# Gathering the last two expert rows as separate down and up halves, with half-row indices and their own semaphores

A Trainium2 kernel in raw Bass, reviewed for correctness before it was run.

## The reference

~~~python
import math
import jax, jax.numpy as jnp
from jax import lax
import numpy as np
D_MODEL = 1024
BATCH = 1
SEQ = 256
DEPTH = 1
HG_HEADS = 4
HG_KDIM = 128
HG_VDIM = 128
HG_WIDTH = HG_HEADS * HG_KDIM
CHUNK = 32
LRU_WIDTH = 512
LRU_BLOCKS = 8
LRU_BLOCK_DIM = LRU_WIDTH // LRU_BLOCKS
CONV_WIDTH = 4
LRU_C = 8.0
D_MIX = HG_WIDTH + LRU_WIDTH
D_IN = 4 * HG_WIDTH + 2 * LRU_WIDTH
D_FF = -(-8 * D_MODEL // (3 * 256)) * 256
EPS = 1e-6
def rms_norm(x, w):
    xf = x.astype(jnp.float32)
    y = xf * lax.rsqrt(jnp.mean(xf * xf, axis=-1, keepdims=True) + EPS)
    return (y * w.astype(jnp.float32)).astype(x.dtype)
def hgrn2_mix(q, f_logit, i, g, lb, norm_w):
    B, S, _ = q.shape
    out_dtype = q.dtype
    qf = jax.nn.silu(q.astype(jnp.float32))
    f = lb + (1.0 - lb) * jax.nn.sigmoid(f_logit.astype(jnp.float32))
    log_f = jnp.log(f)
    k = 1.0 - f
    v = i.astype(jnp.float32)
    n_chunks = S // CHUNK
    def to_chunks(t, d):
        return t.reshape(B, n_chunks, CHUNK, HG_HEADS, d).transpose(1, 0, 3, 2, 4)
    qc, kc, gc, vc = to_chunks(qf, HG_KDIM), to_chunks(k, HG_KDIM), to_chunks(log_f, HG_KDIM), to_chunks(v, HG_VDIM)
    causal = jnp.tril(jnp.ones((CHUNK, CHUNK), dtype=bool))
    def step(state, xs):
        q_, k_, lg, v_ = xs
        b = jnp.cumsum(lg, axis=-2)
        b_last = b[..., -1:, :]
        q_dec = q_ * jnp.exp(b)
        k_dec = k_ * jnp.exp(-b)
        scores = jnp.where(causal, jnp.einsum('bhtk,bhsk->bhts', q_dec, k_dec), 0.0)
        o = jnp.einsum('bhts,bhsv->bhtv', scores, v_) + jnp.einsum('bhtk,bhkv->bhtv', q_dec, state)
        k_state = k_ * jnp.exp(b_last - b)
        new_state = jnp.exp(b_last)[..., 0, :, None] * state + jnp.einsum('bhsk,bhsv->bhkv', k_state, v_)
        return new_state, o
    state0 = jnp.zeros((B, HG_HEADS, HG_KDIM, HG_VDIM), jnp.float32)
    _, o = lax.scan(step, state0, (qc, kc, gc, vc))
    o = o.transpose(1, 0, 3, 2, 4).reshape(B, S, HG_HEADS, HG_VDIM)
    o = o * lax.rsqrt(jnp.mean(o * o, axis=-1, keepdims=True) + EPS) * norm_w.astype(jnp.float32)
    o = o * jax.nn.silu(g.astype(jnp.float32).reshape(B, S, HG_HEADS, HG_VDIM))
    return o.reshape(B, S, HG_WIDTH).astype(out_dtype)
def rglru_mix(xb, gate_b, conv_w, conv_b, wa, ba, wx, bx, a_param):
    B, S, W = xb.shape
    out_dtype = xb.dtype
    x_pad = jnp.pad(xb, ((0, 0), (CONV_WIDTH - 1, 0), (0, 0)))
    xc = conv_b + sum(x_pad[:, tap:tap + S] * conv_w[tap] for tap in range(CONV_WIDTH))
    xc = xc.astype(jnp.float32)
    xblk = xc.reshape(B, S, LRU_BLOCKS, LRU_BLOCK_DIM)
    r = jax.nn.sigmoid(jnp.einsum('bsnd,nde->bsne', xblk, wa.astype(jnp.float32)).reshape(B, S, W) + ba)
    ig = jax.nn.sigmoid(jnp.einsum('bsnd,nde->bsne', xblk, wx.astype(jnp.float32)).reshape(B, S, W) + bx)
    log_a = -LRU_C * r * jax.nn.softplus(-a_param.astype(jnp.float32))
    a = jnp.exp(log_a)
    b_in = jnp.sqrt(-jnp.expm1(2.0 * log_a)) * (ig * xc)
    def combine(lhs, rhs):
        a1, b1 = lhs
        a2, b2 = rhs
        return a1 * a2, a2 * b1 + b2
    _, h = lax.associative_scan(combine, (a, b_in), axis=1)
    y = h * jax.nn.gelu(gate_b.astype(jnp.float32), approximate=True)
    return y.astype(out_dtype)
def first_inputs(seed: int = 0) -> dict:
    key = jax.random.key(seed)
    ks = jax.random.split(key, 20)
    f32 = jnp.float32
    nrm = lambda k, shape, scale: (jax.random.normal(k, shape, f32) * scale)
    s_lru = jax.random.uniform(ks[12], (DEPTH, LRU_WIDTH), f32, 0.9, 0.999) ** (1.0 / LRU_C)
    return {
        'x': nrm(ks[0], (BATCH, SEQ, D_MODEL), 1.0),
        'mix_norm_w': 1.0 + nrm(ks[1], (DEPTH, D_MODEL), 0.02),
        'w_in': nrm(ks[2], (DEPTH, D_MODEL, D_IN), D_MODEL ** -0.5),
        'hg_lb': nrm(ks[3], (DEPTH + 1, HG_WIDTH), 0.5),
        'hg_norm_w': 1.0 + nrm(ks[4], (DEPTH, HG_VDIM), 0.02),
        'conv_w': nrm(ks[5], (DEPTH, CONV_WIDTH, LRU_WIDTH), CONV_WIDTH ** -0.5),
        'conv_b': nrm(ks[6], (DEPTH, LRU_WIDTH), 0.02),
        'lru_wa': nrm(ks[7], (DEPTH, LRU_BLOCKS, LRU_BLOCK_DIM, LRU_BLOCK_DIM), LRU_BLOCK_DIM ** -0.5),
        'lru_ba': nrm(ks[8], (DEPTH, LRU_WIDTH), 0.02),
        'lru_wx': nrm(ks[9], (DEPTH, LRU_BLOCKS, LRU_BLOCK_DIM, LRU_BLOCK_DIM), LRU_BLOCK_DIM ** -0.5),
        'lru_bx': nrm(ks[10], (DEPTH, LRU_WIDTH), 0.02),
        'lru_a': jnp.log(s_lru) - jnp.log1p(-s_lru),
        'w_out': nrm(ks[11], (DEPTH, D_MIX, D_MODEL), D_MIX ** -0.5),
        'ffn_norm_w': 1.0 + nrm(ks[13], (DEPTH, D_MODEL), 0.02),
        'w_gate_up': nrm(ks[14], (DEPTH, D_MODEL, 2 * D_FF), D_MODEL ** -0.5),
        'w_down': nrm(ks[15], (DEPTH, D_FF, D_MODEL), D_FF ** -0.5),
        'final_norm_w': 1.0 + nrm(ks[16], (D_MODEL,), 0.02),
    }
def first_block(x, mix_norm_w, w_in, hg_lb, hg_norm_w, conv_w, conv_b, lru_wa, lru_ba,
              lru_wx, lru_bx, lru_a, w_out, ffn_norm_w, w_gate_up, w_down, final_norm_w):
    lb_all = jnp.cumsum(jax.nn.softmax(hg_lb.astype(jnp.float32), axis=0), axis=0)
    h = x
    for l in range(DEPTH):
        xn = rms_norm(h, mix_norm_w[l])
        proj = jnp.einsum('bsd,de->bse', xn, w_in[l])
        q, f_logit, i_v, g, lru_x, lru_gate = jnp.split(
            proj, [HG_WIDTH, 2 * HG_WIDTH, 3 * HG_WIDTH, 4 * HG_WIDTH, 4 * HG_WIDTH + LRU_WIDTH], axis=-1)
        o_hg = hgrn2_mix(q, f_logit, i_v, g, lb_all[l], hg_norm_w[l])
        o_lru = rglru_mix(lru_x, lru_gate, conv_w[l], conv_b[l], lru_wa[l], lru_ba[l],
                          lru_wx[l], lru_bx[l], lru_a[l])
        mixed = jnp.concatenate([o_hg, o_lru], axis=-1)
        h = h + jnp.einsum('bse,ed->bsd', mixed, w_out[l])
        hn = rms_norm(h, ffn_norm_w[l])
        gate, up = jnp.split(jnp.einsum('bsd,df->bsf', hn, w_gate_up[l]), 2, axis=-1)
        h = h + jnp.einsum('bsf,fd->bsd', jax.nn.silu(gate) * up, w_down[l])
    return rms_norm(h, final_norm_w)
D_MIX_2 = D_MODEL
HEAD_DIM = 64
RET_WIDTH = D_MIX_2 // 2
SB_WIDTH = D_MIX_2 - RET_WIDTH
N_RET_HEADS = RET_WIDTH // HEAD_DIM
N_SB_HEADS = SB_WIDTH // HEAD_DIM
RET_CHUNK = 128
SB_BLOCK = 128
ROPE_BASE = 10000.0
IN_COLS = 4 * RET_WIDTH + 3 * SB_WIDTH
N_KEYS = 128
N_EXPERTS = N_KEYS * N_KEYS
PEER_HEADS = 8
PEER_TOPK = 16
PEER_QDIM = 256
PEER_HALF = PEER_QDIM // 2
PEER_BLOCK = 128
def rms_norm_2(x, gain):
    xf = x.astype(jnp.float32)
    y = xf * lax.rsqrt(jnp.mean(xf * xf, axis=-1, keepdims=True) + EPS)
    return (y * gain.astype(jnp.float32)).astype(x.dtype)
def rotary(x, positions):
    half = HEAD_DIM // 2
    inv_freq = ROPE_BASE ** (-jnp.arange(half, dtype=jnp.float32) / half)
    ang = positions.astype(jnp.float32)[..., None] * inv_freq
    cos = jnp.cos(ang)[:, :, None, :]
    sin = jnp.sin(ang)[:, :, None, :]
    x1 = x[..., :half].astype(jnp.float32)
    x2 = x[..., half:].astype(jnp.float32)
    out = jnp.concatenate([x1 * cos - x2 * sin, x2 * cos + x1 * sin], axis=-1)
    return out.astype(x.dtype)
def retention(q, k, v, positions):
    B, S, H, D = q.shape
    C = RET_CHUNK
    NC = S // C
    q = rotary(q, positions)
    k = rotary(k, positions) * (D ** -0.5)
    log_g = jnp.log1p(-(2.0 ** (-5.0 - jnp.arange(H, dtype=jnp.float32))))
    idx = jnp.arange(C, dtype=jnp.float32)
    rel = idx[:, None] - idx[None, :]
    decay_intra = jnp.where(rel >= 0, jnp.exp(log_g[:, None, None] * jnp.maximum(rel, 0.0)), 0.0)
    xi = jnp.exp(log_g[:, None] * (idx + 1.0))
    zeta = jnp.exp(log_g[:, None] * (C - 1.0 - idx))
    chunk_decay = jnp.exp(log_g * C)
    qc = q.reshape(B, NC, C, H, D)
    kc = k.reshape(B, NC, C, H, D)
    vc = v.reshape(B, NC, C, H, D)
    scores = jnp.einsum('bnihd,bnjhd->bnhij', qc, kc) * decay_intra
    y_intra = jnp.einsum('bnhij,bnjhd->bnihd', scores, vc)
    kv = jnp.einsum('bnjhd,hj,bnjhe->nbhde', kc, zeta, vc).astype(jnp.float32)
    def step(state, kv_i):
        return chunk_decay[None, :, None, None] * state + kv_i, state
    _, states = lax.scan(step, jnp.zeros((B, H, D, D), jnp.float32), kv)
    y_cross = jnp.einsum('bnihd,nbhde,hi->bnihe', qc, states, xi)
    return (y_intra + y_cross).reshape(B, S, H, D)
def head_group_norm(y, gain):
    B, S, H, D = y.shape
    yf = y.astype(jnp.float32)
    mu = jnp.mean(yf, axis=-1, keepdims=True)
    var = jnp.mean(jnp.square(yf - mu), axis=-1, keepdims=True)
    yn = (yf - mu) * lax.rsqrt(var + EPS)
    return yn.reshape(B, S, H * D) * gain.astype(jnp.float32)
def stick_breaking(q, k, v):
    B, S, H, D = q.shape
    NB = S // SB_BLOCK
    q_blocks = q.reshape(B, NB, SB_BLOCK, H, D).transpose(1, 0, 3, 2, 4)
    kt = k.transpose(0, 2, 1, 3)
    vt = v.transpose(0, 2, 1, 3)
    key_pos = jnp.arange(S)
    scale = D ** -0.5
    def block(args):
        qi, start = args
        z = jnp.einsum('bhqd,bhsd->bhqs', qi, kt).astype(jnp.float32) * scale
        q_pos = start + jnp.arange(SB_BLOCK)
        mask = key_pos[None, :] < q_pos[:, None]
        log_beta = jax.nn.log_sigmoid(z)
        log_stay = jnp.where(mask, log_beta - z, 0.0)
        log_w = log_beta + lax.cumsum(log_stay, axis=3, reverse=True) - log_stay
        w = jnp.where(mask, jnp.exp(log_w), 0.0)
        return jnp.einsum('bhqs,bhsd->bhqd', w.astype(vt.dtype), vt)
    starts = jnp.arange(NB) * SB_BLOCK
    out = lax.map(block, (q_blocks, starts))
    return out.transpose(1, 0, 3, 2, 4).reshape(B, S, H, D)
def peer(h, w_query, sub_keys, expert_down, expert_up):
    B, S, Dm = h.shape
    T = B * S
    K = PEER_TOPK
    ht = h.reshape(T, Dm)
    qry = (ht @ w_query).reshape(T, PEER_HEADS, 2, PEER_HALF)
    sub_scores = jnp.einsum('thpc,hpkc->thpk', qry, sub_keys).astype(jnp.float32)
    top_s, top_i = lax.top_k(sub_scores, K)
    cand_s = top_s[:, :, 0, :, None] + top_s[:, :, 1, None, :]
    cand_id = top_i[:, :, 0, :, None] * N_KEYS + top_i[:, :, 1, None, :]
    best_s, best_c = lax.top_k(cand_s.reshape(T, PEER_HEADS, K * K), K)
    expert_id = jnp.take_along_axis(cand_id.reshape(T, PEER_HEADS, K * K), best_c, axis=-1)
    gate = jax.nn.softmax(best_s, axis=-1)
    NBK = T // PEER_BLOCK
    ids = expert_id.reshape(NBK, PEER_BLOCK, PEER_HEADS * K)
    gates = gate.reshape(NBK, PEER_BLOCK, PEER_HEADS * K)
    xs = ht.reshape(NBK, PEER_BLOCK, Dm)
    def block(args):
        xb, ib, gb = args
        u = expert_down[ib]
        a = jnp.einsum('pd,ped->pe', xb, u).astype(jnp.float32)
        act = jax.nn.gelu(a, approximate=False) * gb
        v = expert_up[ib]
        return jnp.einsum('pe,ped->pd', act.astype(xb.dtype), v)
    y = lax.map(block, (xs, ids, gates))
    return y.reshape(B, S, Dm)
def second_inputs(seed: int = 0) -> dict:
    key = jax.random.key(seed)
    ks = jax.random.split(key, 16)
    f32 = jnp.float32
    nrm = lambda k, shape, s: jax.random.normal(k, shape, f32) * s
    return {
        "x": nrm(ks[0], (BATCH, SEQ, D_MODEL), 1.0),
        "c": nrm(ks[1], (BATCH, D_MODEL), 1.0),
        "positions": jnp.broadcast_to(jnp.arange(SEQ, dtype=jnp.int32)[None, :], (BATCH, SEQ)),
        "ada_w": nrm(ks[2], (DEPTH, D_MODEL, 6 * D_MODEL), D_MODEL ** -0.5),
        "ada_b": nrm(ks[3], (DEPTH, 6 * D_MODEL), 0.1),
        "norm1_gain": 1.0 + nrm(ks[4], (DEPTH, D_MODEL), 0.1),
        "norm2_gain": 1.0 + nrm(ks[5], (DEPTH, D_MODEL), 0.1),
        "w_in": nrm(ks[6], (DEPTH, D_MODEL, IN_COLS), D_MODEL ** -0.5),
        "ret_norm_gain": 1.0 + nrm(ks[7], (DEPTH, RET_WIDTH), 0.1),
        "sb_q_gain": 1.0 + nrm(ks[8], (DEPTH, HEAD_DIM), 0.1),
        "sb_k_gain": 1.0 + nrm(ks[9], (DEPTH, HEAD_DIM), 0.1),
        "sb_out_gain": 1.0 + nrm(ks[10], (DEPTH, HEAD_DIM), 0.1),
        "w_out": nrm(ks[11], (DEPTH, D_MIX_2, D_MODEL), D_MIX_2 ** -0.5),
        "peer_w_query": nrm(ks[12], (DEPTH, D_MODEL, PEER_HEADS * PEER_QDIM), D_MODEL ** -0.5),
        "peer_sub_keys": nrm(ks[13], (DEPTH, PEER_HEADS, 2, N_KEYS, PEER_HALF), PEER_HALF ** -0.5),
        "peer_down": nrm(ks[14], (DEPTH, N_EXPERTS, D_MODEL), D_MODEL ** -0.5),
        "peer_up": nrm(ks[15], (DEPTH, N_EXPERTS, D_MODEL), PEER_HEADS ** -0.5),
    }
def second_block(x, c, positions, ada_w, ada_b, norm1_gain, norm2_gain, w_in, ret_norm_gain,
              sb_q_gain, sb_k_gain, sb_out_gain, w_out, peer_w_query, peer_sub_keys,
              peer_down, peer_up):
    B, S, _ = x.shape
    for layer in range(DEPTH):
        mod = jax.nn.silu(c) @ ada_w[layer] + ada_b[layer]
        shift1, scale1, gate1, shift2, scale2, gate2 = jnp.split(mod[:, None, :], 6, axis=-1)
        h = rms_norm_2(x, norm1_gain[layer]) * (1.0 + scale1) + shift1
        proj = h @ w_in[layer]
        r_q, r_k, r_v, r_g, s_q, s_k, s_v = jnp.split(
            proj, np.cumsum([RET_WIDTH] * 4 + [SB_WIDTH] * 2), axis=-1)
        heads_r = lambda t: t.reshape(B, S, N_RET_HEADS, HEAD_DIM)
        heads_s = lambda t: t.reshape(B, S, N_SB_HEADS, HEAD_DIM)
        y_ret = retention(heads_r(r_q), heads_r(r_k), heads_r(r_v), positions)
        y_ret = head_group_norm(y_ret, ret_norm_gain[layer]) * jax.nn.silu(r_g.astype(jnp.float32))
        q_sb = rms_norm_2(heads_s(s_q), sb_q_gain[layer])
        k_sb = rms_norm_2(heads_s(s_k), sb_k_gain[layer])
        y_sb = stick_breaking(q_sb, k_sb, heads_s(s_v))
        y_sb = rms_norm_2(y_sb, sb_out_gain[layer]).reshape(B, S, SB_WIDTH)
        mixed = jnp.concatenate([y_ret.astype(x.dtype), y_sb.astype(x.dtype)], axis=-1) @ w_out[layer]
        x = x + gate1 * mixed
        h2 = rms_norm_2(x, norm2_gain[layer]) * (1.0 + scale2) + shift2
        ffn = peer(h2, peer_w_query[layer], peer_sub_keys[layer], peer_down[layer], peer_up[layer])
        x = x + gate2 * ffn
    return x
def setup_inputs(seed=0):
    out = dict(first_inputs(seed))
    for name, value in second_inputs(seed + 1).items():
        if name != "x":
            out[name + "_2"] = value
    return out
def reference(
    x, mix_norm_w, w_in, hg_lb, hg_norm_w, conv_w, conv_b, lru_wa, lru_ba, lru_wx, lru_bx,
    lru_a, w_out, ffn_norm_w, w_gate_up, w_down, final_norm_w, c_2, positions_2, ada_w_2,
    ada_b_2, norm1_gain_2, norm2_gain_2, w_in_2, ret_norm_gain_2, sb_q_gain_2, sb_k_gain_2,
    sb_out_gain_2, w_out_2, peer_w_query_2, peer_sub_keys_2, peer_down_2, peer_up_2,
):
    x = first_block(
        x, mix_norm_w, w_in, hg_lb, hg_norm_w, conv_w, conv_b, lru_wa, lru_ba, lru_wx, lru_bx,
        lru_a, w_out, ffn_norm_w, w_gate_up, w_down, final_norm_w,
    )
    return second_block(
        x, c_2, positions_2, ada_w_2, ada_b_2, norm1_gain_2, norm2_gain_2, w_in_2,
        ret_norm_gain_2, sb_q_gain_2, sb_k_gain_2, sb_out_gain_2, w_out_2, peer_w_query_2,
        peer_sub_keys_2, peer_down_2, peer_up_2,
    )
_drawn_inputs = setup_inputs
def setup_inputs(seed=0):
    import zlib
    import numpy as np
    out = dict(_drawn_inputs(seed))
    spreads = {}
    factors = {'hg_norm_w': 3.828,
     'lru_ba': 38.463,
     'lru_bx': 24.39,
     'sb_q_gain_2': 2.954,
     'sb_k_gain_2': 2.955,
     'ffn_norm_w': 3.146}
    for name, (base, spread) in spreads.items():
        noise = np.random.default_rng([zlib.crc32(name.encode()), seed]).standard_normal(out[name].shape)
        drawn = base * np.exp(spread * noise) if base else spread * noise
        out[name] = __import__('jax').numpy.asarray(drawn.astype(out[name].dtype))
    for name, factor in factors.items():
        out[name] = (out[name] * factor).astype(out[name].dtype)
    return out
~~~

## The kernel before

This version passed the check below.

Parts that the change does not touch are left out, as marked.

~~~python
import math
from contextlib import ExitStack
import numpy as np
import concourse.bass as bass
from concourse import mybir
ALU = mybir.AluOpType
ACT = mybir.ActivationFunctionType
F32 = mybir.dt.float32
F32R = mybir.dt.float32r
U32 = mybir.dt.uint32
I32 = mybir.dt.int32
AX_X = mybir.AxisListType.X
T = 256
D = 1024
KD = D // 128
FF = 2816
NF = FF // 128
CH = 32
NCH = T // CH
LRU_C = 8.0
EPS = 1e-6
SLOTS = 16
WS = 6
NEXP = 16384
NEG = -3.0e38
VEC = {}
# ... lines 27 to 32 left out
NVEC = _at
CST = {}
# ... lines 35 to 39 left out
NCST = _at
NFIRST = CST["ident"][0]
def shape_constants():
# ... lines 43 to 61 left out
    put("iota", np.tile(np.arange(16), (128, 1)))
# ... lines 63 to 72 left out
class Steps:
    def __init__(self, sem):
        self.sem, self.n, self.value = sem, 0, {}
    def up(self, name):
        self.n += 1
        assert self.value.setdefault(name, self.n) == self.n, name
        return self.sem, 1
    def at(self, name):
        return self.sem, self.value.get(name, 1)
class Blank:
    def __getattr__(self, name):
        return lambda *a, **k: self
class Lookahead:
    def __init__(self, groups):
        self.groups, self.now, self.next, self.held = groups, 0, 0, 0
    def fill(self, upto=None):
        new = []
        while self.next < (len(self.groups) if upto is None else upto) and self.held + len(self.groups[self.next]) <= WS:
            new += self.groups[self.next]
            self.held += len(self.groups[self.next])
            self.next += 1
        return new
    def take(self, us, more=True):
        assert self.groups[self.now] == us
        self.now += 1
        return self.fill(None if more else self.now)
    def used(self, n):
        self.held -= n
def build(nc, xT, vecs, cst, decay, pos, w_in, w_out, w_gu, w_down, ada, w_in2, w_out2, w_q, w_iv, w_sv, w_rv, subk, lru_w,
          peer, out):
    ctx = ExitStack()
    with ctx:
        def sb(name, n, dt=F32):
            return ctx.enter_context(nc.sbuf_tensor(name, [128, n], dt))
        def sem(name):
            return ctx.enter_context(nc.semaphore(name))
        with nc.sbuf_tensor("ring_lo", [128, SLOTS * 1024], F32R) as ring_lo, \
                nc.sbuf_tensor("skip0", [128, 2 * 1024], F32), \
                nc.sbuf_tensor("skip1", [128, 12 * 1024], F32), \
                nc.sbuf_tensor("ahi", [128, 4 * T], F32R) as ahi, nc.sbuf_tensor("alo", [128, 4 * T], F32R) as alo:
            pass
        ring_sb = sb("ring_sb", SLOTS * 1024)
        arena = sb("arena", 14 * 1024)
        subk_sb = sb("subk_sb", 2048)
        with nc.sbuf_tensor("whi_rows", [128, WS * 1024], F32) as whi_rows, nc.sbuf_tensor("x_rows", [128, 4096], F32) as x_rows:
            pass
        whi = sb("whi", WS * 1024, F32R)
        xhi = sb("xhi", 2048, F32R)
        xlo = sb("xlo", 2048, F32R)
        red = sb("red", 192)
        hT = sb("hT", 2048)
        xn = sb("xn", 2048)
        sq = sb("sq", 2048)
        cs = sb("cs", NCST)
        vv = sb("vv", NVEC)
        cosT = sb("cosT", T)
        sinT = sb("sinT", T)
        rstd = sb("rstd", 512)
        stdt = sb("stdt", 512)
        small = sb("small", 256)
        idsb = sb("idsb", 256, U32)
        tiu = sb("tiu", 32, U32)
        bcu = sb("bcu", 16, U32)
        abu = sb("abu", 32, U32)
        pb = [ctx.enter_context(nc.psum_tensor(f"pb{i}", [128, 512], F32)) for i in range(8)]
        def blk(i, n=1024):
            return arena[:, i * 1024:i * 1024 + n]
        def v3(ap, m):
            return ap.rearrange("p (n m) -> p n m", m=m)
        def half(ap, i):
            return ap[:, i * 512:(i + 1) * 512]
        def one_(ap, h):
            return ap[:, h * T:(h + 1) * T]
        def c_(name):
            s, n = CST[name]
            return cs[:, s:s + n]
        def vc(name, j=0, n=1):
            s = VEC[name][0] + j
            return vv[:, s:s + n]
        hk = lambda k: one_(hT, k)
        xk = lambda k: one_(xn, k)
        hi_of = lambda k: one_(xhi, k)
        lo_of = lambda k: one_(xlo, k)
        ah_of = lambda j: one_(ahi, j % 4)
        al_of = lambda j: one_(alo, j % 4)
        kc = lambda k: slice(k * 128, (k + 1) * 128)
        MUL, ADD, SUB, MAX, MIN = ALU.mult, ALU.add, ALU.subtract, ALU.max, ALU.min
        LNEXP, SIGM, GELU = "natural_log_exp_and_others", "sigmoid_and_others", "gelu_and_others"
        s_x = [sem(f"s_x{i}") for i in range(4)]
        s_cst, s_cst2, s_vec, s_pos, s_sub, s_out = (sem(n) for n in ("s_cst", "s_cst2", "s_vec", "s_pos", "s_sub", "s_out"))
        s_slot = [sem(f"s_slot{i}") for i in range(SLOTS + 8)]
        s_row = [sem(f"s_row{i}") for i in range(16)]
        HI, LOV, USED = (Steps(sem(n)) for n in ("s_hi_split", "s_rest_split", "s_unit_used"))
        XHI, XLO, GHI, GLO = (Steps(sem(n)) for n in ("s_x_hi", "s_x_rest", "s_glu_hi", "s_glu_rest"))
        PN, AN, VN = (Steps(sem(n)) for n in ("s_pe_norm", "s_act_norm", "s_dve_norm"))
        PH, AH, VH = (Steps(sem(n)) for n in ("s_pe_hgrn", "s_act_hgrn", "s_dve_hgrn"))
        PL, AL, VL = (Steps(sem(n)) for n in ("s_pe_lru", "s_act_lru", "s_dve_lru"))
        PG, AG, VG = (Steps(sem(n)) for n in ("s_pe_ffn", "s_act_ffn", "s_dve_ffn"))
        PM, AM, VM = (Steps(sem(n)) for n in ("s_pe_mod", "s_act_mod", "s_dve_mod"))
        PS, AS, VS = (Steps(sem(n)) for n in ("s_pe_sb", "s_act_sb", "s_dve_sb"))
        PR, AR, VR = (Steps(sem(n)) for n in ("s_pe_ret", "s_act_ret", "s_dve_ret"))
        PQ, AQ, VQ = (Steps(sem(n)) for n in ("s_pe_query", "s_act_query", "s_dve_query"))
        VT, VTI = Steps(sem("s_dve_topk")), Steps(sem("s_dve_ids"))
        AE = Steps(sem("s_act_gate"))
        VD, AD, PU = (Steps(sem(n)) for n in ("s_dve_dots", "s_act_weights", "s_pe_rows"))
        VO = Steps(sem("s_dve_out"))
        ALL = [HI, LOV, USED, XHI, XLO, GHI, GLO, PN, AN, VN, PH, AH, VH, PL, AL, VL, PG, AG, VG, PM, AM, VM, PS, AS, VS,
               PR, AR, VR, PQ, AQ, VQ, VT, VTI, AE, VD, AD, PU, VO]
        units, place, nth, before, last, groups = [], [], [], [], {}, []
        def unit(src, where=None):
            w = len([p for p in place if p >= 0]) % SLOTS if where is None else where
            u = len(units)
            units.append(src)
            place.append(w)
            before.append(last.get(w))
            nth.append(1 if before[u] is None else nth[before[u]] + 1)
            last[w] = u
            return u
        def pairs(us):
            for i in range(0, len(us), 2):
                groups.append(us[i:i + 2])
            return us
        def ada_kc(n):
            return n % 24 // 3, n // 24 * 3 + n % 3
        U_f = pairs([unit(w_in[4 + i]) for i in range(4)])
        U_qq = pairs([unit(w_in[i]) for i in range(4)])
        U_lx = pairs([unit(w_in[16 + i]) for i in range(4)])
        U_lw = unit(lru_w)
        U_i = pairs([unit(w_iv[i]) for i in range(4)])
        U_lg = pairs([unit(w_in[20 + i]) for i in range(4)])
        U_g = pairs([unit(w_in[12 + i]) for i in range(4)])
        U_wo = pairs([unit(w_out[i]) for i in range(8)])
        U_gate, U_up, U_ada, U_dn, ada_at = [], [], [], [], []
        for j in range(NF + 2):
            if j < NF:
                U_gate.append(unit(w_gu[j]))
                U_up.append(unit(w_gu[NF + j]))
                groups.append([U_gate[j], U_up[j]])
            n = len(U_ada)
            for _ in range(min(48 - n, 2 + (j < 5))):
                k, c = ada_kc(len(U_ada))
                U_ada.append(unit(ada[k * 128:(k + 1) * 128, c * 1024:(c + 1) * 1024]))
# ... lines 215 to 231 left out
        SPLIT = [u for g in groups for u in g]
# ... lines 233 to 237 left out
            if p >= SLOTS + WS:
                return x_rows[:, (p - SLOTS - WS) * 1024:(p - SLOTS - WS + 1) * 1024]
            if p >= SLOTS:
                return whi_rows[:, (p - SLOTS) * 1024:(p - SLOTS + 1) * 1024]
            return ring_sb[:, p * 1024:(p + 1) * 1024]
        def hi_w(u):
            s = half_at[u]
            return whi[:, s * 1024:(s + 1) * 1024]
        def lo_w(u):
            return ring_lo[:, place[u] * 1024:(place[u] + 1) * 1024]
        def landed(u):
            return s_slot[place[u]], 16 * nth[u]
        def rest_of(u):
            return LOV.at(u)
        def freed(u):
            if u in ada_of:
                return VM.at(("ada", ada_of[u]))
            if u == U_lw:
                return PL.at("gates")
            if u in U_dec:
                return VR.at(("sc", 4 * U_dec.index(u) + 3))
            return USED.at(u)
        fin2, finw = small[:, 128:136], small[:, 136:144]
        lbm, e0, e1, lbd, oml = (small[:, 4 * i:4 * i + 4] for i in range(5))
        sp, su, sp_acc, nsp = (small[:, 20 + 8 * i:24 + 8 * i] for i in range(4))
        cs8 = small[:, 52:60]
        w2_ = small[:, 60:64]
        mod = small[:, 64:112]
        g1s, g2s = small[:, 112:120], small[:, 120:128]
        sf, ff, kk, lf, bb, eb, kdec, qs, qdec, vtok, kstT, scT = (blk(i) for i in range(12))
        Sst = arena[:, 12 * 1024:14 * 1024]
        lx, xc, lg, gs = xn[:, 0:1024], xn[:, 1024:2048], bb, qs
        la_, th_, a_, ig_ = kk, lx, ff, lf
        gx = sq[:, 1024:2048]
        posi = arena[:, 13 * 1024:13 * 1024 + T].bitcast(I32)
        accm, acct, x1s = arena[:, 2 * 1024:8 * 1024], blk(9, 3 * 1024), blk(6, 2048)
        sgm = [arena[:, i * T:(i + 1) * T] for i in range(4)]
        sub = [subk_sb[:, 0:1024], subk_sb[:, 1024:2048]]
        r1, r2 = one_(rstd, 0), one_(rstd, 1)
        rq2, rk2, sbq, sbk, rv, sv, rgs = (blk(i) for i in range(7))
        scR = [arena[:, 7 * 1024 + i * 384:7 * 1024 + (i + 1) * 384] for i in range(4)]
        w9 = 9 * 1024 - 512
        az, be, st = ([arena[:, w9 + (4 * a + i) * 384:w9 + (4 * a + i + 1) * 384] for i in range(4)] for a in range(3))
        raw, tmp, yr, ys = sq[:, 0:1024], sq[:, 1024:2048], xn[:, 0:1024], xn[:, 1024:2048]
        SC = [blk(0, 2048), blk(2, 2048)]
        h2t, x2t, g2b = [blk(4), blk(5)], sq[:, 0:1024], subk_sb[:, 0:1024]
        pk = arena[:, 8 * 1024:11 * 1024]
        dgr = [arena[:, 11 * 1024 + i * 128:11 * 1024 + (i + 1) * 128] for i in range(8)]
        gated_out = blk(2)
        xg = [arena[:, 2 * 1024 + 129 * k:2 * 1024 + 129 * (k + 1)] for k in range(KD)]
        rtok, ws = small[:, 0:1], small[:, 2:4]
        qry = [sq[:, 0:512], sq[:, 512:1024]]
        dg = sq[:, 1024:2048]
        f32c = lambda o, n: pk[:, o:o + n]
        tsv, tif, abf, iab = f32c(0, 32), f32c(32, 32), f32c(64, 32), f32c(96, 32)
        bsv, nb, ssum = f32c(128, 16), f32c(144, 1), f32c(145, 1)
        sc2 = f32c(160, 256)
        cand, cand2 = f32c(416, 256), f32c(672, 256)
        eq = f32c(928, 512)
        gts, aa, ae, ex = f32c(1440, 256), f32c(1696, 256), f32c(1952, 256), f32c(2208, 256)
        rows_at = [ring_sb[:, p * 2048:(p + 1) * 2048] for p in range(SLOTS // 2)] + [blk(6, 2048), xn[:, :]]
        rows_at += [whi_rows[:, i * 1024:(i + 2) * 1024] for i in range(0, WS, 2)] + [x_rows[:, i * 2048:(i + 1) * 2048] for i in range(2)]
        rows_at += [blk(12, 2048)]
        GR = [range(i, i + 2) for i in range(0, 8, 2)] + [range(i, i + 4) for i in range(8, 240, 4)]
        GR += [range(i, i + 2) for i in range(240, 244, 2)] + [range(i, i + 1) for i in range(244, 256)]
        NB = len(GR)
        second_at = {4: 0, 6: 1, 11: 2}
        query_at = {7: (3, 0), 8: (3, 1), 9: (4, 0), 10: (4, 1)} | {4 * h - 8 + j: (h, j) for h in range(5, 8) for j in range(2)}
        piece_at = {c + j: (n, j) for n, c in [(2, 20), (3, 32)] + [(n, 16 * n - 24) for n in range(4, 16)] for j in range(8)}
        choose_at = {8: 2, 11: 3} | {4 * n - 3: n for n in range(4, 16)}
        NS = 4
        ADDED = {"n0": 6, "n1": 6, "n2": 4}
        def Sof(c):
            return Sst[:, (c % NS) * 512:(c % NS + 1) * 512]
        def sq_slot(k):
            return 0 if k == 0 else 2 + (k - 1) % 6
        def diag(ap):
            return bass.AP(ap.tensor, ap.offset, [ap.ap[0], [256, 2], [1, 128]])
        where = {}
        row_of = {}
        def sync(e):
            for i in range(4):
                e.dma_start(half(hT, i), half(xT, i)).then_inc(s_x[i], 16)
            e.dma_start(cs[:, 0:NFIRST], cst[:, 0:NFIRST]).then_inc(s_cst, 16)
            e.dma_start(vv[:, :], vecs).then_inc(s_vec, 16)
            for u, src in enumerate(units):
                if u == 2:
                    e.dma_start(cs[:, NFIRST:], cst[:, NFIRST:]).then_inc(s_cst2, 16)
                    e.dma_start(posi, pos.to_broadcast([128, T])).then_inc(s_pos, 16)
                if u in U_f[0:2]:
                    continue
                if before[u] is not None:
                    e.wait_ge(*freed(before[u]))
                if place[u] >= SLOTS:
                    e.wait_ge(*USED.at(U_rg[3]))
                e.dma_start(slot(u), src).then_inc(s_slot[place[u]], 16)
            e.wait_ge(s_out, 64)
        def pe(e):
            freed_at = {}
# ... lines 337 to 539 left out
            for j in range(NF):
                gemm([U_gate[j], U_up[j]], ("gu", j), (VG, ("glu", j)), fresh="n1" if j == 0 else None)
                if j < 2:
                    continue
                k = j - 2
                u = U_dn[k]
# ... lines 546 to 748 left out
                        mm = e.matmul(pb[b][:, j * 128:(j + 1) * 128], slot(u)[:, kc(k)], xk(k)[:, tile * 128:(tile + 1) * 128],
                                      start=k == 0 and j == 0, stop=k == KD - 1, skip_group_check=True)
                        if k == KD - 1 and tile == 1:
                            mm.then_inc(*USED.up(u))
                        elif k == KD - 1 and j == 1:
                            mm.then_inc(*PQ.up(("qry", h)))
            def query_half(h, j):
                if j == 0:
                    where["qry", h] = bank((AQ, ("qry", h)))
                u = U_wq[2 * h + j]
                e.wait_ge(*landed(u))
                for k in range(KD):
                    mm = e.matmul(one_(pb[where["qry", h]], j), slot(u)[:, kc(k)], xk(k), start=k == 0, stop=k == KD - 1)
                mm.then_inc(*USED.up(u))
            def scores(h, tiles):
                name = (h,) if len(tiles) == 2 else (h, tiles[0])
                b = where[("SC",) + name] = bank((AQ, ("SC",) + name))
                e.wait_ge(*AQ.at(("qry",) + name))
                for i, tile in enumerate(tiles):
                    for p in range(2):
                        c = (2 * h + p) % 8
                        mm = e.matmul(pb[b][:, (2 * i + p) * 128:(2 * i + p + 1) * 128],
                                      qry[h % 2][:, p * T + tile * 128:p * T + tile * 128 + 128],
                                      sub[h // 4][:, c * 128:(c + 1) * 128], start=True, stop=True)
                mm.then_inc(*PQ.up(("SC",) + name))
            def turned(src, tile, name):
                for g in range(2):
                    b = bank((AQ, (name, g)))
                    where[name, g] = b
                    for n in range(4):
                        mm = e.transpose(pb[b][:, n * 128:(n + 1) * 128], src(4 * g + n)[:, tile * 128:(tile + 1) * 128], c_("ident"))
                    mm.then_inc(*PQ.up((name, g)))
            def gate_rows():
                for g in range(2):
                    b = bank((AQ, ("g2b", g)))
                    where["g2b", g] = b
                    for n in range(4):
                        k = 4 * g + n
                        e.wait_ge(*VQ.at(("dg", k)))
                        mm = e.matmul(pb[b][:, n * 128:(n + 1) * 128], c_("ones"), dg[:, k * 128:(k + 1) * 128], start=True, stop=True)
                    mm.then_inc(*PQ.up(("g2b", g)))
            def add_rows(i):
                for col in GR[i]:
                    tile = col // 128
                    o = rows_at[row_of[col][0]]
                    begin, end = col % 128 == 0, col % 128 == 127
                    if begin:
                        bank((VO, (tile, 0)), 4 + 2 * tile)
                        bank((VO, (tile, 1)), 5 + 2 * tile)
                    e.wait_ge(s_row[row_of[col][0]], row_of[col][1])
                    e.wait_ge(*AD.at(("dg", col)))
                    mm = e.matmul(pb[4 + 2 * tile][:, :], dgr[col % 8], o[:, 1024:1536], start=begin, stop=end)
                    if end:
                        mm.then_inc(*PU.up(("half", tile)))
                    e.matmul(pb[5 + 2 * tile][:, :], dgr[col % 8], o[:, 1536:2048], start=begin,
                             stop=end).then_inc(*PU.up(("row", col)))
            for p in range(2):
                b = where["first", p] = bank((VT, (0, p, "max2")))
                if p == 0:
                    e.wait_ge(s_sub, 32)
                e.wait_ge(*VQ.at(("qry", 0, 0, p)))
                e.matmul(pb[b][:, 0:128], qry[0][:, p * T:p * T + 128], sub[0][:, p * 128:(p + 1) * 128], start=True,
                         stop=True).then_inc(*PQ.up(("SC", 0, 0, p)))
            second_out(0)
            second_out(1)
            e.wait_ge(*AN.at(("n3", "full", 7, 0)))
            turned(xk, 0, ("h2t", 0))
            query_tile(1, 0)
            second_out(2)
            scores(1, (0,))
            second_out(3)
            def second_sums():
                b = where["n3", 1] = bank((AN, ("n3", "ln", 1)))
                e.wait_ge(*AN.at(("n3", "squares")))
                for k in range(KD):
                    mm = e.matmul(pb[b][:, 0:128], c_("ones"), one_(sq, k)[:, 128:256], start=k == 0, stop=k == KD - 1)
                mm.then_inc(*PN.up(("n3", 1)))
            for i in range(NB + 1):
                if i == 61:
                    keep_clock(10)
                if i:
                    add_rows(i - 1)
                if i == 2:
                    second_sums()
                if i == 6:
                    scores(2, (0,))
                if i - 1 in second_at:
                    scores(second_at[i - 1], (1,))
                if i - 1 in query_at and query_at[i - 1][1]:
                    scores(query_at[i - 1][0], (0, 1))
                if i == 5:
                    query_tile(2, 0)
                if i in second_at:
                    query_tile(second_at[i], 1)
                if i in query_at:
                    query_half(*query_at[i])
                if i == 18:
                    turned(xk, 1, ("h2t", 1))
                if i == 19:
# ... lines 848 to 1288 left out
        def dve(e):
# ... lines 1290 to 1422 left out
            for i in range(2):
                take(U_lx[2 * i:2 * i + 2])
                e.wait_ge(*AL.at(("lx", i)))
                for j in (2 * i, 2 * i + 1):
                    e.tensor_scalar(one_(xc, j), one_(lx, j), vc("conv", 12 + j), vc("convb", j), MUL, ADD).then_inc(*VL.up(("xc", j, 3)))
                    for tap in (2, 1, 0):
                        s = 3 - tap
                        e.wait_ge(*VL.at(("xc", j, tap + 1)))
                        e.scalar_tensor_tensor(out=xc[:, j * T + s:(j + 1) * T], in0=lx[:, j * T:(j + 1) * T - s],
                                               scalar=vc("conv", tap * 4 + j), in1=xc[:, j * T + s:(j + 1) * T], op0=MUL,
                                               op1=ADD).then_inc(*VL.up(("xc", j, tap) if tap else ("xc", j)))
            hgm = c_("hgm").bitcast(U32).unsqueeze(1).broadcast_to([128, 4, 128])
            for tile in range(2):
                e.wait_ge(*PH.at(("sc", tile)))
# ... lines 1437 to 1509 left out
            MAGIC = 12582912.0
# ... lines 1511 to 1513 left out
            PI_ = 3.1415925
# ... lines 1515 to 1761 left out
            def best_of_list(n, p):
                tile, h = n // 8, n % 8
                if p == 0:
                    if tile == 0:
                        e.wait_ge(*AQ.at(("SC", h) if h >= 3 else ("SC", h, 0)))
                    e.wait_ge(*VT.at((n - 1, "gates")))
                    e.wait_ge(*VTI.at(n - 1))
                s = SC[tile][:, (2 * h + p) * 128:(2 * h + p + 1) * 128]
                if p:
# ... lines 1771 to 1808 left out
            def first_expert():
# ... lines 1810 to 1812 left out
                e.scalar_tensor_tensor(out=idsb[:, 0:1], in0=tif[:, 0:1], scalar=128.0, in1=tif[:, 16:17], op0=MUL,
                                       op1=ADD).then_inc(*VTI.up("first"))
            def first_eight():
                e4 = eq[:, 0:128].rearrange("p (a s m) -> p a s m", a=2, m=8)
# ... lines 1817 to 1832 left out
                e.wait_ge(*VT.at((0, 0, "pick")))
                e.tensor_reduce(two(iab, 0, 8), e4, AX_X, ADD).then_inc(*VT.up((0, 0, "iab")))
                e.wait_ge(*VT.at((0, 0, "iab")))
                e.scalar_tensor_tensor(out=idsb[:, 1:8], in0=iab[:, 1:8], scalar=128.0, in1=iab[:, 17:24], op0=MUL,
                                       op1=ADD).then_inc(*VTI.up("half"))
            def other_eight():
                list_rest(0)
                list_rest(1)
                pair_up(0)
                e.wait_ge(*VT.at((0, "cand")))
                e.match_replace(cand2, bsv[:, 0:8], cand, NEG).then_inc(*VT.up((0, "best", "rest")))
                best_second(0)
            def piece(n, j):
                if j < 2:
                    best_of_list(n, j)
                elif j == 2:
                    pair_up(n)
                elif j == 3:
                    best_first(n)
                elif j == 4:
                    best_second(n)
                elif j == 5:
                    e.wait_ge(*VT.at((n, "best", "index2")))
                    marks(n, 0, 16)
                elif j == 6:
                    numbers(n, 0, 16)
                else:
                    gates(n)
            def decode(n, a, b):
                marks(n, a, b)
                numbers(n, a, b)
            def two(ap, a, b):
                return ap.rearrange("p (a s) -> p a s", a=2)[:, :, a:b]
            def marks(n, a, b):
                m, part_ = b - a, slice(a, b)
                e4 = eq[:, 0:32 * m].rearrange("p (a s m) -> p a s m", a=2, m=16)
                e.tensor_scalar(abu[:, a:b], bcu[:, part_], 4, None, ALU.logical_shift_right).then_inc(*VT.up((n, a, "row")))
                e.tensor_scalar(abu[:, 16 + a:16 + b], bcu[:, part_], 15, None, ALU.bitwise_and).then_inc(*VT.up((n, a, "col")))
                e.wait_ge(*VT.at((n, a, "col")))
                e.tensor_copy(two(abf, a, b), two(abu[:, :], a, b)).then_inc(*VT.up((n, a, "abf")))
                e.wait_ge(*VT.at((n, a, "abf")))
                e.tensor_tensor(e4, c_("iota").unsqueeze(1).unsqueeze(1).broadcast_to([128, 2, m, 16]),
                                two(abf, a, b).unsqueeze(3).broadcast_to([128, 2, m, 16]), ALU.is_equal).then_inc(*VT.up((n, a, "eq")))
            def numbers(n, a, b):
                m = b - a
                e4 = eq[:, 0:32 * m].rearrange("p (a s m) -> p a s m", a=2, m=16)
                e.wait_ge(*VT.at((n, a, "eq")))
                e.tensor_tensor(e4, e4, tif.rearrange("p (a m) -> p a m", a=2).unsqueeze(2).broadcast_to([128, 2, m, 16]),
                                MUL).then_inc(*VT.up((n, a, "pick")))
                e.wait_ge(*VT.at((n, a, "pick")))
                e.tensor_reduce(two(iab, a, b), e4, AX_X, ADD).then_inc(*VT.up((n, a, "iab")))
                e.wait_ge(*VT.at((n, a, "iab")))
                e.scalar_tensor_tensor(out=idsb[:, n * 16 + a:n * 16 + b], in0=iab[:, a:b], scalar=128.0, in1=iab[:, 16 + a:16 + b],
                                       op0=MUL, op1=ADD).then_inc(*VTI.up(n))
            def gates(n):
                e.wait_ge(*AE.at(n))
                e.reciprocal(ssum, ssum).then_inc(*VT.up((n, "inv")))
                e.wait_ge(*VT.at((n, "inv")))
                e.tensor_scalar(gts[:, n * 16:(n + 1) * 16], ex[:, n * 16:(n + 1) * 16], ssum, None, MUL).then_inc(*VT.up((n, "gates")))
            def dot(col):
                tile = col // 128
                s, v = row_of[col]
                o = rows_at[s][:, 0:1024]
                e.wait_ge(s_row[s], v)
                if col % 128 == 0:
                    for g in range(2):
                        e.wait_ge(*AQ.at((("h2t", tile), g)))
                e.tensor_tensor_reduce(o, o, h2t[tile], 1.0, 0.0, MUL, ADD, aa[:, col:col + 1]).then_inc(*VD.up(("dot", col)))
            def weigh(i):
                cols = slice(GR[i].start, GR[i].stop)
                e.wait_ge(*AD.at(("gelu", i)))
                e.wait_ge(*VT.at((GR[i].start // 16, "gates")))
                e.tensor_tensor(ae[:, cols], ae[:, cols], gts[:, cols], MUL).then_inc(*VD.up(("act", i)))
            def prepare(i):
                for col in GR[i]:
                    dot(col)
                    if col == GR[i][-1]:
                        weigh(i)
                    if col in piece_at:
                        piece(*piece_at[col])
            def finish(tile):
                for g in range(2):
                    gsl = slice(g * 512, (g + 1) * 512)
                    e.wait_ge(*(PU.at(("half", tile)) if g == 0 else PU.at(("row", 128 * tile + 127))))
                    e.wait_ge(*AQ.at(("g2b", g)))
                    if tile == 0 and g == 0:
                        e.wait_ge(*PQ.at(("g2b", 1)))
                    if tile:
                        e.wait_ge(*VO.at((0, "x", g)))
                    e.tensor_tensor(dg[:, gsl], pb[4 + 2 * tile + g][:, :], g2b[:, gsl], MUL).then_inc(*VO.up((tile, g)))
                    e.wait_ge(*VO.at((tile, g)))
                    e.wait_ge(*AQ.at((("x2t", tile), g)))
                    e.tensor_tensor(x2t[:, gsl], x2t[:, gsl], dg[:, gsl], ADD).then_inc(*VO.up((tile, "x", g)))
            list_head(0)
            list_head(1)
            first_expert()
            first_eight()
            first_norm()
            other_eight()
            dot(0)
            dot(1)
            gates(0)
            weigh(0)
            e.wait_ge(*VT.at((0, "best", "index2")))
            decode(0, 8, 16)
            dot(2)
            dot(3)
            weigh(1)
            best_of_list(1, 0)
            dot(4)
            best_of_list(1, 1)
            dot(5)
            weigh(2)
            second_add()
            pair_up(1)
            dot(6)
            best_first(1)
            dot(7)
            weigh(3)
            best_second(1)
            dot(8)
            second_norm()
            dot(9)
            e.wait_ge(*VT.at((1, "best", "index2")))
            marks(1, 0, 16)
            dot(10)
            numbers(1, 0, 16)
            dot(11)
            weigh(4)
            gates(1)
            for i in range(5, NB + 1):
                if i < NB:
                    prepare(i)
                if i == 12:
                    e.wait_ge(*PN.at(("n3", 1)))
                    for k in range(KD):
                        e.tensor_scalar(dg[:, k * 128:(k + 1) * 128], c_("ident"), mod[:, 40 + k:41 + k], None, MUL).then_inc(*VQ.up(("dg", k)))
                if i in (34, NB):
                    finish(0 if i == 34 else 1)
        def pool(e):
            through = (VN.at(("wo2", 0, 0)),)
            free = [(SLOTS // 2, through), (SLOTS // 2 + 7, through), (SLOTS // 2 + 6, (USED.at(U_rg[3]),))]
            free += [(place[U_wo2[2 * i]] // 2, (USED.at(U_wo2[2 * i + 1]),)) for i in range(4)]
            after = {GR[i - 1][-1]: h for i, h in second_at.items()} | {GR[i - 1][-1]: h for i, (h, j) in query_at.items() if j}
            uses = [0] * len(rows_at)
            for col in range(256):
                s, until = free.pop(0)
                uses[s] += 1
                row_of[col] = (s, 16 * uses[s])
                if col < 2:
                    e.wait_ge(*VTI.at(("first", "half")[col]))
                elif col == 8 or col % 16 == 0:
                    e.wait_ge(*VTI.at(col // 16))
                for step in until:
                    e.wait_ge(*step)
                e.indirect_dma_start(rows_at[s], None, peer,
                                     bass.IndirectOffsetOnAxis(ap=idsb[:, col:col + 1], axis=0)).then_inc(s_row[s], 16)
                free.append((s, (PU.at(("row", col)),)))
                if col in after:
                    h = after[col]
                    p = place[U_wq[2 * h]]
                    free.append((p // 2 if p < SLOTS else SLOTS // 2 + 2 + (p - SLOTS) // 2, (USED.at(U_wq[2 * h + 1]),)))
                    if h == 7:
                        free.append((SLOTS // 2 + 1, (USED.at(U_wq[15]), AQ.at((("h2t", 1), 1)))))
        for program in (pool, pe, act, dve):
            program(Blank())
        for steps in ALL:
            steps.n = 0
        block = ctx.enter_context(nc.Block())
        @block.sync
        def _(e):
            sync(e)
        @block.gpsimd
        def _(e):
            pool(e)
        @block.scalar
        def _(e):
            act(e)
        @block.vector
        def _(e):
            dve(e)
        @block.tensor
        def _(e):
            pe(e)
def kernel(**inputs):
    import numpy as _np
    import concourse.bacc as _bacc
    from concourse import mybir as _mybir
    from concourse.bass_utils import run_bass_kernel_spmd as _run
    a = {k: _np.asarray(v) for k, v in inputs.items()}
    def fm(v):
        return v.reshape(-1, 128).T
    def units(w):
        n = w.shape[1] // 128
        return _np.ascontiguousarray(w.reshape(8, 128, n, 128).transpose(2, 1, 0, 3)).reshape(n, 128, 1024)
    def rows(w):
        return _np.ascontiguousarray(w.reshape(4, 2, 128, 512).transpose(0, 2, 1, 3)).reshape(4, 128, 1024)
    def twice(v):
        return _np.concatenate([v.reshape(-1), v.reshape(-1)]).reshape(128, 1)
    vecs = _np.concatenate([
        fm(a["mix_norm_w"]), fm(a["ffn_norm_w"]), fm(a["final_norm_w"]), fm(a["norm1_gain_2"]), fm(a["norm2_gain_2"]),
        fm(a["conv_w"][0]), fm(a["conv_b"]), fm(a["lru_ba"]), fm(a["lru_bx"]), fm(a["lru_a"]),
        fm(a["hg_lb"][0]), fm(a["hg_lb"][1]), fm(a["hg_norm_w"]), fm(a["ret_norm_gain_2"]),
        twice(a["sb_q_gain_2"]), twice(a["sb_k_gain_2"]), twice(a["sb_out_gain_2"]), fm(a["ada_b_2"]), fm(a["c_2"]),
    ], axis=1)
    lw = _np.zeros((128, 8, 128), _np.float32)
    for g, w in enumerate((a["lru_wa"][0], a["lru_wx"][0])):
        for j in range(4):
            lw[0:64, g * 4 + j, 0:64] = w[2 * j]
            lw[64:128, g * 4 + j, 64:128] = w[2 * j + 1]
    cst, dec = shape_constants()
    arrays = {
        "xT": a["x"][0].T.reshape(8, 128, 256).transpose(1, 0, 2).reshape(128, 2048),
        "vecs": vecs, "cst": cst, "decay": dec, "pos": a["positions_2"],
# ... lines 2047 to 2052 left out
        "lru_w": lw.reshape(128, 1024),
        "peer": _np.concatenate([a["peer_down_2"][0], a["peer_up_2"][0]], axis=1),
    }
    nc = _bacc.Bacc("TRN2", target_bir_lowering=False, num_devices=1)
    feed, args = {}, []
    for name, v in arrays.items():
        v = _np.ascontiguousarray(v)
        feed[f"in_{name}"] = v
        args.append(nc.dram_tensor(f"in_{name}", v.shape, _mybir.dt.from_np(v.dtype), kind="ExternalInput").ap())
    o = nc.dram_tensor("out_0", (256, 1024), _mybir.dt.float32, kind="ExternalOutput").ap()
# ... lines 2063 to 2066 left out
~~~

## The change

The last two gathered expert rows set the tail of the PEER phase, because the dot product cannot start until a full 2048-wide row has landed. The change views the expert table as 32768 rows of 1024 and gathers the down halves of columns 254 and 255 first, on the usual row semaphores. The up halves follow on two new semaphores that only the tensor engine waits for. The vector engine computes the half-row indices `2*id` and `2*id + 1` right after the last list's expert ids.

~~~diff
--- before.py
+++ after.py
@@ -130,8 +130,9 @@
         rstd = sb("rstd", 512)
         stdt = sb("stdt", 512)
         small = sb("small", 256)
         idsb = sb("idsb", 256, U32)
+        halves = sb("halves", 4, U32)
         tiu = sb("tiu", 32, U32)
         bcu = sb("bcu", 16, U32)
         abu = sb("abu", 32, U32)
         pb = [ctx.enter_context(nc.psum_tensor(f"pb{i}", [128, 512], F32)) for i in range(8)]
@@ -161,8 +162,9 @@
         s_x = [sem(f"s_x{i}") for i in range(4)]
         s_cst, s_cst2, s_vec, s_pos, s_sub, s_out = (sem(n) for n in ("s_cst", "s_cst2", "s_vec", "s_pos", "s_sub", "s_out"))
         s_slot = [sem(f"s_slot{i}") for i in range(SLOTS + 8)]
         s_row = [sem(f"s_row{i}") for i in range(16)]
+        s_up = [sem(f"s_up{i}") for i in range(2)]
         HI, LOV, USED = (Steps(sem(n)) for n in ("s_hi_split", "s_rest_split", "s_unit_used"))
         XHI, XLO, GHI, GLO = (Steps(sem(n)) for n in ("s_x_hi", "s_x_rest", "s_glu_hi", "s_glu_rest"))
         PN, AN, VN = (Steps(sem(n)) for n in ("s_pe_norm", "s_act_norm", "s_dve_norm"))
         PH, AH, VH = (Steps(sem(n)) for n in ("s_pe_hgrn", "s_act_hgrn", "s_dve_hgrn"))
@@ -283,8 +285,9 @@
         h2t, x2t, g2b = [blk(4), blk(5)], sq[:, 0:1024], subk_sb[:, 0:1024]
         pk = arena[:, 8 * 1024:11 * 1024]
         dgr = [arena[:, 11 * 1024 + i * 128:11 * 1024 + (i + 1) * 128] for i in range(8)]
         gated_out = blk(2)
+        peer_halves = peer.rearrange("e (h d) -> (e h) d", h=2)
         xg = [arena[:, 2 * 1024 + 129 * k:2 * 1024 + 129 * (k + 1)] for k in range(KD)]
         rtok, ws = small[:, 0:1], small[:, 2:4]
         qry = [sq[:, 0:512], sq[:, 512:1024]]
         dg = sq[:, 1024:2048]
@@ -794,9 +797,12 @@
                     begin, end = col % 128 == 0, col % 128 == 127
                     if begin:
                         bank((VO, (tile, 0)), 4 + 2 * tile)
                         bank((VO, (tile, 1)), 5 + 2 * tile)
-                    e.wait_ge(s_row[row_of[col][0]], row_of[col][1])
+                    if col >= 254:
+                        e.wait_ge(s_up[col - 254], 16)
+                    else:
+                        e.wait_ge(s_row[row_of[col][0]], row_of[col][1])
                     e.wait_ge(*AD.at(("dg", col)))
                     mm = e.matmul(pb[4 + 2 * tile][:, :], dgr[col % 8], o[:, 1024:1536], start=begin, stop=end)
                     if end:
                         mm.then_inc(*PU.up(("half", tile)))
@@ -1883,8 +1889,14 @@
                 e.tensor_reduce(two(iab, a, b), e4, AX_X, ADD).then_inc(*VT.up((n, a, "iab")))
                 e.wait_ge(*VT.at((n, a, "iab")))
                 e.scalar_tensor_tensor(out=idsb[:, n * 16 + a:n * 16 + b], in0=iab[:, a:b], scalar=128.0, in1=iab[:, 16 + a:16 + b],
                                        op0=MUL, op1=ADD).then_inc(*VTI.up(n))
+                if n == 15:
+                    e.scalar_tensor_tensor(out=iab[:, 0:2], in0=iab[:, 14:16], scalar=128.0, in1=iab[:, 30:32], op0=MUL,
+                                           op1=ADD).then_inc(*VT.up("last ids"))
+                    e.wait_ge(*VT.at("last ids"))
+                    e.tensor_scalar(halves[:, 0:2], iab[:, 0:2], 2.0, None, MUL).then_inc(*VTI.up("downs"))
+                    e.tensor_scalar(halves[:, 2:4], iab[:, 0:2], 2.0, 1.0, MUL, ADD).then_inc(*VTI.up("ups"))
             def gates(n):
                 e.wait_ge(*AE.at(n))
                 e.reciprocal(ssum, ssum).then_inc(*VT.up((n, "inv")))
                 e.wait_ge(*VT.at((n, "inv")))
@@ -1984,8 +1996,14 @@
                 elif col == 8 or col % 16 == 0:
                     e.wait_ge(*VTI.at(col // 16))
                 for step in until:
                     e.wait_ge(*step)
+                if col >= 254:
+                    if col == 254:
+                        e.wait_ge(*VTI.at("ups"))
+                    e.indirect_dma_start(rows_at[s][:, 0:1024], None, peer_halves,
+                                         bass.IndirectOffsetOnAxis(ap=halves[:, col - 254:col - 253], axis=0)).then_inc(s_row[s], 16)
+                    continue
                 e.indirect_dma_start(rows_at[s], None, peer,
                                      bass.IndirectOffsetOnAxis(ap=idsb[:, col:col + 1], axis=0)).then_inc(s_row[s], 16)
                 free.append((s, (PU.at(("row", col)),)))
                 if col in after:
@@ -1993,8 +2011,11 @@
                     p = place[U_wq[2 * h]]
                     free.append((p // 2 if p < SLOTS else SLOTS // 2 + 2 + (p - SLOTS) // 2, (USED.at(U_wq[2 * h + 1]),)))
                     if h == 7:
                         free.append((SLOTS // 2 + 1, (USED.at(U_wq[15]), AQ.at((("h2t", 1), 1)))))
+            for i in range(2):
+                e.indirect_dma_start(rows_at[row_of[254 + i][0]][:, 1024:2048], None, peer_halves,
+                                     bass.IndirectOffsetOnAxis(ap=halves[:, 2 + i:3 + i], axis=0)).then_inc(s_up[i], 16)
         for program in (pool, pe, act, dve):
             program(Blank())
         for steps in ALL:
             steps.n = 0
~~~

## The check

The check is the build for the chip, then a run in the instruction-level simulator with its race detector on. The run must end, and the outputs must be finite and agree with the reference within bounds. The ways it can end:

A. it passes
B. a data race: two accesses to the same memory (SBUF, PSUM or DRAM) that nothing orders, a PSUM bank conflict among them
C. a semaphore race: a wait that different increments can meet, or an increment or clear that is not ordered with a wait and can change what the wait sees
D. deadlock or hang: instructions wait on each other for ever, whether the build finds the cycle, the simulator stops, or the run times out
E. NaN or inf turns up in an output or on the way
F. wrong values: finite, but they differ from the reference by more than the check allows
G. a read of memory that was never written or still holds another tile's data, or an access out of bounds
H. the build refuses the kernel: no space, an operand or instruction that the hardware rules do not allow, or a check of the builder such as low-precision accumulation
I. the chip stops the program with an error

## The review, before the run

**Least trusted: reuse of `iab` as scratch.** In `numbers(15, 0, 16)` the `idsb` instruction reads `iab[:, 0:16]` and `iab[:, 16:32]` and increments VTI. The next vector instruction writes `iab[:, 0:2]` with no `wait_ge(*VTI.at(15))` between them.
- This is a write after a read on one in-order engine. The first instruction streams its inputs before the second writes, so the values are safe.
- The Trainium skill's VectorE page warns about same-engine read-after-write without a semaphore. It does not warn about this direction.
- Elsewhere the kernel does wait in this direction. `best_of_list` waits `VTI.at(n - 1)` before `iab` is rewritten, and `finish` waits `VO.at((0, "x", g))` before `dg` is rewritten.
- Those waits may be caution. The `gates` wait beside the first has no hazard visible in the shown lines. If the detector demands a completion edge for every same-engine pair, this place is a data race.

**The dependent reads.** Both `halves` writes read the new `iab[:, 0:2]` after `wait_ge(*VT.at("last ids"))`, so the read-after-write is covered. They write disjoint columns 0:2 and 2:4.

**Index values.** `iab[:, 14:16]` and `iab[:, 30:32]` are the two key numbers of picks 14 and 15 of list 15, which are columns 254 and 255. Ids reach 16383, so the half indices reach 32767. That is exact in fp32 and in range for 32768 rows. The fp32-to-U32 conversion on output matches how `idsb` is written.

**Table view.** `"e (h d) -> (e h) d"` on a contiguous [16384, 2048] table merges to stride 1024 at offset 0. Index 2e is the down half and 2e+1 the up half. The gather must take its row stride from the rearranged view. If it took 2048 from the underlying tensor, it would leave the table.

**Index readiness.** Pool waits `VTI.at("ups")` at column 254, after both index writes on the same counter. The later up gathers follow in Pool program order. `"downs"` and `"ups"` come after step 15, so earlier VTI values do not move.

**Row buffers.** Before each down gather Pool takes a slot and waits on its `until` steps, normally `PU.at(("row", col))` of the previous tenant. The up gather fills `[:, 1024:2048]` of the same slot later in Pool order, so it inherits that edge. The in-place `dot` touches only 0:1024 and does not overlap the up gather. The skipped `free.append` cannot matter: column 255 pops an older entry from the front of `free`, and no column follows it. No key of `after` reaches 254.

**Semaphore counts.** `dot(254)` and `dot(255)` still wait `s_row[s] >= 16*uses[s]`, and each down gather adds one 16. Each `s_up[i]` receives exactly one increment of 16 and PE waits for 16. The DMA skill page makes the full 16 the proof that data has landed. PE reads only `o[:, 1024:2048]`, so dropping its `s_row` wait there is sound.

**Deadlock.** `numbers(15)` runs after `dot(222)`. Pool already waited for `VTI.at(15)` at column 240. The new steps depend only on vector work. The up gathers have no wait of their own, and `dot` for the last columns does not need them.

**Dry pass.** The new Steps names are unique. `numbers` is called once for n = 15, so the `up` assertion holds. `row_of` is filled before PE reads it.

**Space.** `halves` adds 16 bytes per partition, before any padding, after the aliased overlays, so no overlay address moves. Two more semaphores fit. SBUF is fairly full, but 16 bytes should fit.

**Uninitialised reads and numerics.** Each half read has just been gathered. The arithmetic of dot and accumulation is unchanged.

The one open point is the unguarded `iab` overwrite. In-order execution protects its values, and every cross-engine edge is closed.

Chances: A 0.51, B 0.35, C 0.01, D 0.02, E 0.01, F 0.02, G 0.03, H 0.04, I 0.01

Forecast: A

## The result

The version failed with a data race.

~~~text
RaceCondition: Single-core race (core 0)
WRITE(arena) without proper synchronization with prior op READ(arena) which is DVE instruction #1550, but this WRITE is only synchronized with DVE instructions through #1549.
Prior Instruction I-6053 : DVE TensorScalarPtr wait:S[s_dve_topk]>=422 out=[dt.uint32@idsb_set+240:[[256, 128], [1, 16]]] in=[dt.float32@arena_set+8288:[[14336, 128], [1, 16]], 128, dt.float32@arena_set+8304:[[14336, 128], [1, 16]]] op0=AluOpType.mult reverse0=False op1=AluOpType.add reverse1=False apply_transpose=False is_tensor_scalar_addr=False is_scalar_tensor_tensor=True is_tensor_tensor_scan=False negate_second_output=False  update:S[s_dve_ids]++1
Current Instruction I-6054 : DVE TensorScalarPtr out=[dt.float32@arena_set+8288:[[14336, 128], [1, 2]]] in=[dt.float32@arena_set+8302:[[14336, 128], [1, 2]], 128, dt.float32@arena_set+8318:[[14336, 128], [1, 2]]] op0=AluOpType.mult reverse0=False op1=AluOpType.add reverse1=False apply_transpose=False is_tensor_scalar_addr=False is_scalar_tensor_tensor=True is_tensor_tensor_scan=False negate_second_output=False  update:S[s_dve_topk]++1
~~~

## The repair

A later version passed the same check. Against the failing version:

~~~diff
--- before.py
+++ after.py
@@ -1885,18 +1885,19 @@
                 e.wait_ge(*VT.at((n, a, "eq")))
                 e.tensor_tensor(e4, e4, tif.rearrange("p (a m) -> p a m", a=2).unsqueeze(2).broadcast_to([128, 2, m, 16]),
                                 MUL).then_inc(*VT.up((n, a, "pick")))
                 e.wait_ge(*VT.at((n, a, "pick")))
                 e.tensor_reduce(two(iab, a, b), e4, AX_X, ADD).then_inc(*VT.up((n, a, "iab")))
                 e.wait_ge(*VT.at((n, a, "iab")))
                 e.scalar_tensor_tensor(out=idsb[:, n * 16 + a:n * 16 + b], in0=iab[:, a:b], scalar=128.0, in1=iab[:, 16 + a:16 + b],
                                        op0=MUL, op1=ADD).then_inc(*VTI.up(n))
                 if n == 15:
+                    e.wait_ge(*VTI.at(n))
                     e.scalar_tensor_tensor(out=iab[:, 0:2], in0=iab[:, 14:16], scalar=128.0, in1=iab[:, 30:32], op0=MUL,
                                            op1=ADD).then_inc(*VT.up("last ids"))
                     e.wait_ge(*VT.at("last ids"))
                     e.tensor_scalar(halves[:, 0:2], iab[:, 0:2], 2.0, None, MUL).then_inc(*VTI.up("downs"))
                     e.tensor_scalar(halves[:, 2:4], iab[:, 0:2], 2.0, 1.0, MUL, ADD).then_inc(*VTI.up("ups"))
             def gates(n):
                 e.wait_ge(*AE.at(n))
                 e.reciprocal(ssum, ssum).then_inc(*VT.up((n, "inv")))
                 e.wait_ge(*VT.at((n, "inv")))
~~~

## Why

The fault is the missing wait in front of the new block in `numbers`.

For n = 15 and a = 0 the last old instruction writes `idsb[:, n * 16 + a:n * 16 + b]`. It reads `iab[:, a:b]` and `iab[:, 16 + a:16 + b]` and increments VTI. The next vector instruction is the new one with `out=iab[:, 0:2]`. It reuses the first two columns of `iab` as scratch, and nothing stands between the two.

The addresses in the report confirm this.
- `pk` starts at arena column 8192, and `iab` is `f32c(96, 32)`, so `iab` starts at 8288.
- I-6053 writes `idsb_set+240`, which is 15 × 16. It reads 16 columns at 8288 and 16 at 8304.
- I-6054 writes 2 columns at 8288 and reads 8302 and 8318, which are `iab[:, 14:16]` and `iab[:, 30:32]`.
- The overlap is columns 8288 and 8289: read by I-6053, overwritten by I-6054.

The last wait the vector engine made is `VT.at((n, a, "iab"))`, printed as `S[s_dve_topk]>=422`. It covers the `tensor_reduce` that fills `iab`. It does not cover the `idsb` instruction, whose completion is counted on the other semaphore, `s_dve_ids`. That fits the message: the write is "only synchronized with DVE instructions through #1549", and the prior read is #1550. Issue order on the vector engine did not count for the detector here as ordering between a read and a later overwrite.

For earlier lists this gap did not exist. The next writer of the columns just read came in the next list, and `best_of_list` begins each list after list 0 with `e.wait_ge(*VTI.at(n - 1))`. The new block overwrites `iab` inside the same list, before any such wait.

The repair is one line, `e.wait_ge(*VTI.at(n))`, placed in the `n == 15` branch before the scratch write. `VTI.up(n)` is the increment of the `idsb` instruction itself, so the wait holds the overwrite until that instruction has completed. It cures the ordering rather than hiding it: a real edge now joins the read to the write. It cannot hang, because the increment belongs to an earlier instruction of the same in-order queue.

Nothing else differs between the failing version and the passing one. The half-row view of the table, the two `s_up` semaphores, the split gathers, the skipped `free.append` and the changed wait on the tensor engine are therefore all unchanged in a version that passed.

The evidence does not settle whether the failing version would have produced right values, because the run stopped at the race. Writing the two ids to columns that nothing reads at that point would also remove the overlap. That variant was not run.

## On a chip

Nothing shown settles this. The Trainium skill's VectorE page says the next op does not start until the pipeline has emptied, but adds that an op which is not held starts earlier. Its measured hazards without a semaphore are reads after writes, not overwrites after reads. Harm looks unlikely, since the read columns 0 and 1 are the first the earlier instruction streams, but no page or run guarantees it.

## The review in hindsight

The review found the exact place, named the overlapping instructions and the missing `wait_ge(*VTI.at(15))`, and put 0.35 on B, but forecast A.

The wrong step is not "This is a write after a read on one in-order engine", which is true, but the weight given to "Those waits may be caution." It argued that the values survive, while the check asks whether something orders the two accesses. Its forecast took issue order as enough, against the two waits in the kernel that it had itself cited.

The kernel had a hint. In `finish`, the `dg` columns are read by the vector engine's add into `x2t`, and the second tile overwrites them on the same engine. The code waits `VO.at((0, "x", g))` in between, and that overwrite is the visible dependence the wait serves. `best_of_list` waits `VTI.at(n - 1)` before the next list can rewrite `iab`, which is the same buffer and the same reader.

Such waits in a passing kernel are a hint that the detector may want an order there, though the pass alone does not show that it does. The closing sentence, "every cross-engine edge is closed", blames nothing wrongly, but the fault lay in the same-engine edge that the review had just called its one open point.

## What to carry to other kernels

When a change reuses a scratch buffer as an output, find its last reader on each engine and DMA queue and check for a wait that covers that reader's own completion, even when reader and writer share an engine. A wait on the instruction that filled the buffer does not cover the instruction that then reads it. In this hand-synchronised kernel, a vector instruction that overwrote what the vector instruction before it read, with issue order alone between them, was reported as a race by the simulator's detector. If the old code waits before reusing a buffer, check that a new reuse placed earlier is also ordered after the buffer's last reader, by a wait or an explicit drain.
